# A change to a kernel

A Trainium2 kernel in raw Bass. Each change is traced through the code before it is run; then its result is given, and at the end why.

## The inputs

From the reference program:

~~~python
D_MODEL = 1024
BATCH = 1
SEQ = 256
DEPTH = 2
N_MIXERS = 2
PLE_DIM = 256
FFN_HIDDEN = ((8 * D_MODEL // 3 + 255) // 256) * 256
DA_HEADS = 8
DA_HEAD_DIM = D_MODEL // (2 * DA_HEADS)
Q_BLOCK = 128
NA_HEADS = 16
NA_HEAD_DIM = D_MODEL // NA_HEADS
GRID_W = 64
NA_KR = 8
NA_KC = 16
NORM_EPS = 1e-6
SUBLN_EPS = 1e-5
N_HEADS = 16
HEAD_DIM = D_MODEL // N_HEADS
HD = N_HEADS * HEAD_DIM
D_FF = ((8 * D_MODEL + 3 * 256 - 1) // (3 * 256)) * 256
BLOCK_Q = 128
N_A = DEPTH // 2
N_B = DEPTH - N_A
EPS = 1e-6
_drawn_inputs = setup_inputs
def setup_inputs(seed=0):
    out = dict(first_inputs(seed))
    for name, value in second_inputs(seed + 1).items():
        if name != "x":
            out[name + "_2"] = value
    return out
def setup_inputs(seed=0):
    import zlib
    import numpy as np
    out = dict(_drawn_inputs(seed))
    spreads = {}
    factors = {'norm_ple': 5.791,
     'da_lambda_k1': 8.0,
     'da_lambda_q2': 8.0,
     'na_b_qkv': 3.836,
     'attn_norm_g_2': 2.789,
     'shared_norm_g_2': 3.397,
     'shared_b_f_2': 5.372,
     'shared_k_norm_g_2': 8.0,
     'fox_q_norm_g_2': 8.0,
     'ple_norm_g_2': 8.0}
    for name, (base, spread) in spreads.items():
        noise = np.random.default_rng([zlib.crc32(name.encode()), seed]).standard_normal(out[name].shape)
        drawn = base * np.exp(spread * noise) if base else spread * noise
        out[name] = __import__('jax').numpy.asarray(drawn.astype(out[name].dtype))
    for name, factor in factors.items():
        out[name] = (out[name] * factor).astype(out[name].dtype)
    return out
~~~

## The kernel

This version passes the check below. Parts that the changes do not touch are left out, as marked.

~~~python
from contextlib import ExitStack
import math
import concourse.bass as bass
from concourse import mybir
F32 = mybir.dt.float32
F32R = mybir.dt.float32r
BF16 = mybir.dt.bfloat16
ALU = mybir.AluOpType
ACT = mybir.ActivationFunctionType
AX_X = mybir.AxisListType.X
P = 128
S = 256
T = S // P
D = 1024
KB = D // P
F = 2816
GC_COLS = 256
NG = F // GC_COLS
PD = 256
HG = 4
L_DA, L_NA, L_SB, L_FX = range(4)
LAYERS = 4
SCALE = 0.125
LAM_INIT = 0.8 - 0.6 * math.exp(-0.3 * 0)
MASKED = -1e30
RPB_ROW = 64
EPS = 1e-6
# ... lines 28 to 33 stand in the diff
    return [n for n, (k0, k1) in enumerate(X_PARTS) if k0 <= kb < k1][0]
def splits(u):
    return u + 1 + min(u + 1, 2)
def landed(u):
    return 32 * (u // RING + (u % RING > 1))
LO_AHEAD = AHEAD - 1
U_QKV = 0
QK_UNITS, V_UNITS = KB // 2, KB // 4
GROUP_UNITS = QK_UNITS + V_UNITS
# ... lines 43 to 46 left out
U_FFN = U_GU0 + 4
U_DOWN_LAST = U_FFN + 6 * (NG - 1)
U_PROJ = U_DOWN_LAST + 2
U_GATE = U_PROJ + 2
UNITS = U_GATE + KB
G_WO, G_DOWN, G_GATE, GROUPS = 4, 5, 6, 7
def outs(b, L, g):
    if b < 2:
        return GROUPS * L + g
    return (GROUPS - HG // 2) * L + (g // 2 if g < G_WO else g - HG // 2)
def count(labels):
    return {x: n + 1 for n, x in enumerate(labels)}
# ... lines 59 to 84 left out
def steps(tables, L, s, place="front"):
# ... lines 86 to 104 left out
def split_scores(L):
    return L < L_SB
# ... lines 107 to 121 left out
def halves_at(r):
    return (2 * r, 2 * r + 1)
def turn_events():
    ev = []
    for L in range(LAYERS):
        for s in range(UNITS):
# ... lines 128 to 132 left out
            if L < L_FX and s == RS_SLOT:
                ev.append(("rs", L))
            for name, j in all_steps(L, s):
                if name.startswith("turnqk") and not across(L, j):
                    ev += [("qk", L, j, t) for t in tiles_of(name)]
                elif name.startswith("turnp"):
                    t = int(name[-1])
                    ev += [("p", L, j, t, n) for n in range(len(p_blocks(L, t)) // 4)]
                elif name in ("pv0", "pv1"):
# ... lines 142 to 155 stand in the diff
ATT = count([(L, j, t) for L in range(LAYERS) for j in range(HG) for t in range(T)])
SOFT = count([(L, j, t) for L in (L_DA, L_NA, L_FX) for j in range(HG) for t in range(T)])
GAIN_MIX, GAIN_FFN, GAIN_PLE = [0, 8, 48, 56], [16, 24, 64, 72], [32, 40, 80, 88]
GAIN_SHARED, GAIN_SUB, GAIN_K, GAIN_Q, GAIN_FINAL, GAIN_ROWS = 96, 104, 105, 106, 107, 115
def halves(q):
    return q // 2, q % 2
def unit_parts(L, s):
    if s < U_WO:
        b = s % GROUP_UNITS
        kv_gain = GAIN_SHARED if L == L_FX else GAIN_MIX[L]
        if b >= QK_UNITS:
            at = kv_gain + V_UNITS * 2 * (s // GROUP_UNITS % 2) + 2 * (b - QK_UNITS)
            return [(512 * k, 512 * k + 512, at + k) for k in range(2)]
        if L == L_FX:
            return [(512 * k + 256 * x, 512 * k + 256 * x + 256, g + 2 * b + k)
                    for k in range(2) for x, g in enumerate((GAIN_MIX[L], GAIN_SHARED))]
        return [(512 * k, 512 * k + 512, GAIN_MIX[L] + 2 * b + k) for k in range(2)]
    if s < U_GU0:
        return [(0, 1024, GAIN_SUB if L == L_DA else None)]
    if s < U_DOWN_LAST:
        b = s - U_GU0 if s < U_FFN else (s - U_FFN) % 6
        if b < 4:
            return [(0, 512, GAIN_FFN[L] + 2 * b), (512, 1024, GAIN_FFN[L] + 2 * b + 1)]
        return [(0, 1024, None)]
    if s < U_GATE:
        return [(0, 1024, None)]
    return [(0, 1024, GAIN_PLE[L] + s - U_GATE)]
def build(nc, a, out):
    ctx = ExitStack()
    with ctx:
        def sb(name, shape, dt=F32):
            return ctx.enter_context(nc.sbuf_tensor(name, shape, dt))
        def ps(name, shape):
            return ctx.enter_context(nc.psum_tensor(name, shape, F32))
        def sem(name):
            return ctx.enter_context(nc.semaphore(name))
        raw = sb("raw", [P, RING, 1024])
# ... lines 193 to 200 stand in the diff
        ghi, glo = split_qg[:, 0:2, :], split_qg[:, 2:4, :]
        qklo = split_qg
        phi = sb("phi", [P, 2, S], F32R)
        plo = sb("plo", [P, 2, S], F32R)
        side = sb("side", [P, PD // P, S])
        qkv = sb("qkv", [P, 2, T, 768])
# ... lines 207 to 212 stand in the diff
        nab = sb("nab", [P, 2, 768])
        fin_gain = sb("fin_gain", [P, D])
        qk32 = fin_gain[:, :].rearrange("p (k c) -> p k c", k=4)
        ident = sb("ident", [P, P])
        gain = sb("gain", [P, GAIN_ROWS])
        spare = sb("spare", [P, D // 2])
        junk, rs_across = spare[:, :].bitcast(BF16), spare[:, 0:S]
# ... lines 220 to 222 left out
        rstd = sb("rstd", [P, len(NORMS), T])
# ... lines 224 to 248 left out
        dist = nab[:, :, 0:S]
        nfc = sb("nfc", [P, T, 16])
        rpb_rows = nab[0:120, 0, S:S + 62].rearrange("p (i c) -> p i c", i=2)
        rpb_back = nab[0:120, 1, S:S + 2 * RPB_ROW].rearrange("p (i c) -> p i c", i=2)
        rpb_dram = nc.dram_tensor("rpb_scratch", (120, 2, RPB_ROW), F32, kind="Internal").ap()
# ... lines 254 to 260 stand in the diff
        hi_done, lo_done, unit_done = sem("hi_done"), sem("lo_done"), sem("unit_done")
        acc_done = sem("acc_done")
        bank_out = [sem(f"bank_out{b}") for b in range(4)]
# ... lines 264 to 269 stand in the diff
        turn_hi = sem("turn_hi")
        turn_out = [sem(f"turn_out{b}") for b in range(2)]
        x_in, nab_in = [sem(f"x_in{t}") for t in range(T)], [sem(f"nab_in{i}") for i in range(2)]
        x_t_in, x_t_hi, x_t_lo = [sem(f"x_t_in{n}") for n in range(len(X_PARTS))], sem("x_t_hi"), sem("x_t_lo")
        gains_in, side_in, misc_in = sem("gains_in"), sem("side_in"), sem("misc_in")
        side_hi, side_lo, lam_loaded = sem("side_hi"), sem("side_lo"), sem("lam_loaded")
        gains_ready = sem("gains_ready")
        consts, zero_ready = sem("consts"), sem("zero_ready")
        scaled_ready = sem("scaled_ready")
        ss_ready, rstd_ready, fin_ready = sem("ss_ready"), sem("rstd_ready"), sem("fin_ready")
        scores_done, z_ready, mx_ready, e_ready = (sem("scores_done"), sem("z_ready"), sem("mx_ready"),
                                                   sem("e_ready"))
        p_ready = sem("p_ready")
        a_ready, sp_ready, arg_ready = sem("a_ready"), sem("sp_ready"), sem("arg_ready")
        so_ready, ro_ready = sem("so_ready"), sem("ro_ready")
        rpb_load, rpb_store = sem("rpb_load"), sem("rpb_store")
        bias_ready, rpb_in = sem("bias_ready"), sem("rpb_in")
        sq_ready, sh_ready, rh_ready = sem("sq_ready"), sem("sh_ready"), sem("rh_ready")
        lam_dot, lam_exp = sem("lam_dot"), sem("lam_exp")
        wf_g, wf_hi, wf_ready = sem("wf_g"), sem("wf_hi"), sem("wf_ready")
        f_ready, f_sp, nfc_ready, nfc_store, nfc_load = (sem("f_ready"), sem("f_sp"), sem("nfc_ready"),
                                                         sem("nfc_store"), [sem(f"nfc_load{j}") for j in range(HG)])
        act_link, dve_link, pool_link = sem("act_link"), sem("dve_link"), sem("pool_link")
        out_stored = sem("out_stored")
        def acc_wait(eng, L, g, b, last):
# ... lines 295 to 299 left out
            if own:
                eng.wait_ge(acc_done, (jobs + 3 * (GROUPS - HG)) * L + done)
            else:
                eng.wait_ge(unit_done, UNITS * L + last + 1)
        def wait_out(eng, e):
            eng.wait_ge(turn_out[e % 2], e // 2 + 1)
        def rs(L, n, t):
            i = NORM[(L, n)] - 1
            return rstd[:, i, t:t + 1]
# ... lines 309 to 320 left out
        def _(sp):
# ... lines 322 to 344 left out
            def gu_parts(L, u, b, c0):
                gate, up, at = gate_up(L)
# ... lines 347 to 352 left out
            for L in range(LAYERS):
                base = UNITS * L
                v_w = v_cols[L]
                for s in range(U_QKV, U_WO):
# ... lines 357 to 368 left out
                    else:
                        w, at = v_w
# ... lines 371 to 409 left out
        def _(pool):
# ... lines 411 to 422 left out
            def alibi(j):
                pool.wait_ge(dist_ready, T)
                for blk in range(2):
                    slope = 2.0 ** -(2 * j + blk + 1)
                    for t in range(T):
                        for par in range(2):
                            at = par * 512 + blk * 256
                            last = pool.tensor_scalar(bias[:, t, j, at:at + S], dist[:, t, :], -slope, 1.0 / SCALE,
# ... lines 431 to 467 left out
            def later_tables():
                link(pool.memset(strict[:, :], 0.0))
                link(pool.affine_select(out=strict[:, P:S], in_=strict[:, P:S], compare_op=ALU.is_gt, fill=MASKED,
                                        base=0, pattern=[[-1, P]], channel_multiplier=1))
                link(pool.memset(incl[:, :], 0.0))
                link(pool.affine_select(out=incl[:, :], in_=incl[:, :], compare_op=ALU.is_ge, fill=MASKED,
                                        base=0, pattern=[[-1, P]], channel_multiplier=1))
# ... lines 475 to 482 left out
                for r in range(2):
                    w = window[64 * r:64 * r + 64]
                    link(pool.affine_select(out=w[:, 0:48], in_=w[:, 0:48], compare_op=ALU.is_ge, fill=MASKED,
                                            base=8, pattern=[[1, 48]], channel_multiplier=-1))
                    link(pool.affine_select(out=w[:, 16:64], in_=w[:, 16:64], compare_op=ALU.is_gt, fill=MASKED,
                                            base=8 - 16, pattern=[[-1, 48]], channel_multiplier=1))
# ... lines 489 to 495 left out
            def rpb_window(t, j):
                for par in range(2):
                    b = bias[:, t, j, par * 512:par * 512 + 512].rearrange("p (r c) -> p r c", c=64)
                    last = pool.tensor_tensor(b, b, window[:, ::-1].unsqueeze(1).to_broadcast([P, 8, 64]), ALU.add)
                return last
            alibi(0)
            for L in range(LAYERS):
# ... lines 503 to 534 left out
                if L == L_DA:
# ... lines 536 to 538 left out
                    for n, (t, j) in enumerate(pieces):
# ... lines 540 to 543 left out
                        last = rpb_window(t, j)
# ... lines 545 to 549 left out
        def _(act):
# ... lines 551 to 561 left out
            def split(u, parts, turns=0):
                act.wait_ge(weights_in[u % RING], turns * 32 + landed(u))
                if not isinstance(turns, int) or u >= RING:
                    act.wait_ge(unit_done, turns * 6 + (u - RING + 1))
                for c0, c1, g in parts:
                    scale = 1.0 if g is None else gain[:, g:g + 1]
                    ins = act.activation(whi[:, u % RING, c0:c1], raw[:, u % RING, c0:c1], ACT.Copy, scale=scale)
                ins.then_inc(hi_done, 1)
# ... lines 570 to 693 left out
            def hidden_sig(L, t, bank):
                act.activation(aT[:, 0, t * 256:t * 256 + 256], bank[:, 0:256], ACT.Sigmoid, scale=rs(L, 1, t))\
                    .then_inc(sig_done, 1)
# ... lines 697 to 707 left out
            for L in range(LAYERS):
                base = UNITS * L
                for s in range(U_FFN):
# ... lines 711 to 727 left out
                    if L == 2 and s == 1:
                        act.wait_ge(bank_out[2], outs(2, L, 0))
                        act.wait_ge(bank_out[3], outs(3, L, 0))
# ... lines 731 to 740 left out
                    if L == L_SB and s == 11:
                        act.wait_ge(wf_g, 1)
                        act.activation(wfhi[:, :, :], wfg[:, :, :], ACT.Copy).then_inc(wf_hi, 1)
# ... lines 744 to 746 left out
                    if L == L_FX and s == 6:
                        act.wait_ge(nfc_store, 16)
                        act.dma_start(bias[:, 1, 0, :], nfc_dram[0:4, :].rearrange("h (a c) -> a (h c)", a=1)
                                      .to_broadcast([P, 4 * S])).then_inc(nfc_load[0], 16)
# ... lines 751 to 755 left out
                    if s == SIDE_SLOT:
                        act.wait_ge(side_in, 16 * (L + 1))
                        act.activation(phi[:, :, :], side[:, :, :], ACT.Copy).then_inc(side_hi, 1)
                g0 = 13 * L
                act.wait_ge(rstd_ready, NORM[(L, 1)])
                act.wait_ge(gu_done, g0 + 1)
# ... lines 762 to 796 stand in the diff
                        for t in range(T):
                            if t == 0:
                                act.wait_ge(gu_done, g0 + 12 + hf)
                            else:
                                act.wait_ge(unit_done, base + U_PROJ + hf + 1)
                            act.activation(z[:, t, hf * 512:hf * 512 + 512], sc[:, t, :], ACT.Copy)\
                                .then_inc(proj_out, 1)
                    if s in (U_GATE - 1, U_GATE):
                        turn_x(L, 2, halves_at(s - U_GATE + 1))
# ... lines 806 to 808 left out
                act.wait_ge(rstd_ready, NORM[(L, 2)])
                for q in range(4):
                    hf, t = halves(q)
                    acc_wait(act, L, G_GATE, q, UNITS - 1)
                    act.activation(aT[:, t, hf * 512:hf * 512 + 512], acc[q][:, :], ACT.Sigmoid,
                                   scale=rs(L, 2, t)).then_inc(gate_sig, 1)
# ... lines 815 to 817 left out
        def _(dve):
# ... lines 819 to 823 left out
            def split(u, parts, turns=0):
                dve.wait_ge(hi_done, turns * 6 + splits(u))
                for c0, c1, g in parts:
                    w, hi, lo = (x[:, u % RING, c0:c1] for x in (raw, whi, wlo))
                    if g is None:
                        ins = dve.tensor_tensor(lo, w, hi.bitcast(F32), ALU.subtract)
                    else:
                        ins = dve.scalar_tensor_tensor(out=lo, in0=w, scalar=gain[:, g:g + 1],
                                                       in1=hi.bitcast(F32), op0=ALU.mult, op1=ALU.subtract)
                ins.then_inc(lo_done, 1)
            def split_first(u):
                for k in range(2):
# ... lines 836 to 839 left out
                    dve.scalar_tensor_tensor(out=lo, in0=w, scalar=gain[:, g:g + 1], in1=hi.bitcast(F32),
                                             op0=ALU.mult, op1=ALU.subtract).then_inc(lo_done, 1)
# ... lines 842 to 845 left out
            def lo_half(label, lo, hi, src, e, turns=0, per=0):
                dve.wait_ge(turn_hi, turns * per + SPLIT[label])
                dve.tensor_tensor(lo, src, hi.bitcast(F32), ALU.subtract).then_inc(turn_out[e % 2], 1)
            def turn_x(L, n, quarters):
                for q in quarters:
                    hf, t = halves(q)
                    e = EV[("x", L, n, q)]
                    at = (slice(None), slice(4 * hf, 4 * hf + 4), slice(t * P, (t + 1) * P))
                    lo_half(("x", L, n, q), xlo[at], xhi[at],
                            tb[e % 2][:, :].rearrange("p (k c) -> p k c", k=4), e)
            def add_to_h(L, g, last, quarters):
                for q in quarters:
# ... lines 858 to 864 stand in the diff
                    c = slice(hf * 512, hf * 512 + 512)
                    dve.wait_ge(gate_sig, 4 * L + q + 1)
                    dve.wait_ge(proj_out, 4 * L + q + 1)
                    dve.tensor_tensor(aT[:, t, c], aT[:, t, c], z[:, t, c], ALU.mult).then_inc(gated, 1)
                    dve.wait_ge(gated, 4 * L + q + 1)
                    dve.tensor_tensor(h[:, t, c], h[:, t, c], aT[:, t, c], ALU.add).then_inc(bank_out[q], 1)
            def final_scaled():
                for q in range(4):
                    dve.wait_ge(bank_out[q], outs(q, 2, 0))
                for t in range(T):
                    dve.tensor_tensor(aT[:, t, :], h[:, t, :], fin_gain[:, :], ALU.mult).then_inc(scaled_ready, 1)
            def final_norm():
                dve.wait_ge(rstd_ready, NORM[(1, 3)])
                dve.wait_ge(turned, EV[("x", 2, 0, 3)] + 1)
                for t in range(T):
                    dve.scalar_tensor_tensor(out=h[:, t, :], in0=h[:, t, :], scalar=rs(1, 3, t),
                                             in1=fin_gain[:, :], op0=ALU.mult, op1=ALU.mult).then_inc(fin_ready, 1)
            def scores(L, j, t):
# ... lines 883 to 887 left out
                elif L in (L_NA, L_SB):
                    dve.wait_ge(bias_ready, HG + T)
                elif L == L_FX:
                    dve.wait_ge(bias_ready, HG + T + j + 1)
                dve.wait_ge(scores_done, ATT[(L, j, t)])
                if L == L_SB:
                    m = strict[:, S - kk:S] if t == 0 else strict[:, :]
                    scale = rs_scale[:, t:t + 1] if across(L, j) else SCALE
                    dve.scalar_tensor_tensor(out=zt, in0=src, scalar=scale, in1=m.unsqueeze(1).to_broadcast([P, 4, kk]),
                                             op0=ALU.mult, op1=ALU.add).then_inc(z_ready, 1)
                    return
                for x in range(4):
                    add, to, prod = bias[:, t, j, x * S:x * S + kk], zt[:, x, :], src[:, x, :]
                    if L == L_NA:
                        add, to, prod = (y.rearrange("p (r c) -> p r c", c=64) for y in (add, to, prod))
                        add = add[:, :, ::-1]
# ... lines 904 to 939 left out
            def attention(L, name, j):
# ... lines 941 to 990 left out
                elif name == "turnqk":
                    for t in range(T):
                        e, at = EV[("qk", L, j, t)], (slice(None), slice(None), slice(t * P, (t + 1) * P))
                        lo_half(("qk", L, j, t), qklo[at], qkT[at],
                                tb[e % 2][:, :].rearrange("p (k c) -> p k c", k=4), e)
                elif name == "headnorm":
                    for t in range(T):
                        dve.wait_ge(rh_ready, 2 * j + t + 1)
                        dve.tensor_tensor(qkv[:, B, t, 0:512].rearrange("p (x c) -> p x c", c=64),
                                          acc[t][:, :].rearrange("p (x c) -> p x c", c=64),
                                          r_h[:, t, :].unsqueeze(2).to_broadcast([P, 8, 64]), ALU.mult)\
                            .then_inc(bank_out[t], 1)
                elif name == "mask":
# ... lines 1004 to 1008 left out
                    dve.tensor_tensor(src[:, :, P:S], src[:, :, P:S], m, ALU.add).then_inc(bias_ready, 1)
# ... lines 1010 to 1015 left out
                elif name.startswith("turnp"):
                    if ("p", L, j, t, 1) in EV:
                        e = EV[("p", L, j, t, 1)]
                        dve.wait_ge(turned, e + 1)
                        dve.tensor_copy(aT[:, t, 512:1024], tb[e % 2][:, :]).then_inc(turn_out[e % 2], 1)
                elif name in ("pv0", "pv1"):
                    e = EV[("pv", L, j, t)]
                    dve.wait_ge(ro_ready, 2 * j + t + 1)
                    dve.tensor_tensor(o[:, t, :].rearrange("p (x c) -> p x c", x=2),
                                      tb[e % 2][:, 0:256].rearrange("p (x c) -> p x c", x=2),
                                      r_o[:, t, :].unsqueeze(2).to_broadcast([P, 2, P]), ALU.mult)\
                        .then_inc(turn_out[e % 2], 1)
                elif name in ("turno", "pvt"):
                    e = EV[("o", L, j)]
                    at = (slice(None), slice(2 * j, 2 * j + 2))
                    lo_half(("o", L, j), olo[at], ohi[at], tb[e % 2][:, :].rearrange("p (k c) -> p k c", k=2), e)
            def qk_scaling(L, j):
                for b in range(2) if split_scores(L) else [1]:
                    acc_wait(dve, L, j, b, GROUP_UNITS * j + QK_UNITS - 1)
# ... lines 1035 to 1052 stand in the diff
            def split_x(n):
                k0, k1 = X_PARTS[n]
                dve.wait_ge(x_t_hi, n + 1)
                dve.tensor_tensor(xlo[:, k0:k1, :], x_t[:, k0:k1, :], xhi[:, k0:k1, :].bitcast(F32), ALU.subtract)\
                    .then_inc(x_t_lo, 1)
# ... lines 1058 to 1062 left out
            for L in range(LAYERS):
                base = UNITS * L
                for s in range(U_FFN):
# ... lines 1066 to 1078 left out
                    if L < L_FX and s == RS_SLOT:
                        e = EV[("rs", L)]
                        dve.wait_ge(turned, e + 1)
                        link(dve.tensor_scalar(rs_scale[:, :], rstd[:, NORM[(L, 0)] - 1, :], SCALE, None, ALU.mult))
                        dve.tensor_copy(rs_across, tb[e % 2][:, 0:S]).then_inc(turn_out[e % 2], 1)
# ... lines 1084 to 1130 left out
                    if L == L_DA and s == GAIN_SLOT:
                        g2 = gain[:, GAIN_MIX[L_SB]:GAIN_MIX[L_SB] + KB]
                        dve.tensor_tensor(g2, g2, gain[:, GAIN_FINAL:GAIN_ROWS], ALU.mult)
                        dve.tensor_scalar(gain[:, GAIN_SUB:GAIN_SUB + 1], gain[:, GAIN_SUB:GAIN_SUB + 1],
                                          1.0 - LAM_INIT, None, ALU.mult).then_inc(gains_ready, 1)
# ... lines 1136 to 1147 left out
                    if L == L_SB and s == 8:
# ... lines 1149 to 1151 left out
                        for q in range(2):
                            ins = dve.tensor_tensor(dst[:, q], src[:, q], gg, ALU.mult)
                        ins.then_inc(wf_g, 1)
                    if L == L_SB and s == 13:
                        dve.wait_ge(wf_hi, 1)
                        dve.tensor_tensor(wflo[:, :, :], wfg[:, :, :], wfhi[:, :, :].bitcast(F32), ALU.subtract)\
                            .then_inc(wf_ready, 1)
                    if s == SIDE_SLOT:
                        dve.wait_ge(side_hi, L + 1)
# ... lines 1161 to 1190 stand in the diff
                    if s in (U_GATE - 1, U_GATE):
                        turn_x(L, 2, halves_at(s - U_GATE + 1))
                    split_ahead(L, s)
                if L + 1 < LAYERS:
                    gated_side(L, [0, 1])
# ... lines 1196 to 1202 left out
        def _(pe):
            def use(e, turns=0):
                if e >= 2:
                    pe.wait_ge(turn_out[e % 2], turns + e // 2)
            def ready(u, turns=0):
                pe.wait_ge(lo_done, turns * 6 + splits(u))
            def three(dst, xh, xl, wh, wl, first, last):
                pe.matmul(dst, xh, wh, start=first, stop=False)
                pe.matmul(dst, xh, wl, start=False, stop=False)
                return pe.matmul(dst, xl, wh, start=False, stop=last)
# ... lines 1213 to 1215 left out
            def wide_unit(L, s, kb, xh, xl, first, last, g, turns=0):
                u = UNITS * L + s
                ready(u, turns)
                for b in range(4):
                    half, t = halves(b)
                    cols = slice(half * 512, half * 512 + 512)
                    if first and outs(b, L, g):
                        pe.wait_ge(bank_out[b], outs(b, L, g))
# ... lines 1224 to 1266 left out
            def qkv_unit(L, s):
# ... lines 1268 to 1276 left out
                first, last = kb == 0, kb == KB - 2
                for t in range(T):
                    bank = 2 * half + t
                    x_wait(L, 0, s, 0, t)
                    if first and outs(bank, L, j):
                        pe.wait_ge(bank_out[bank], outs(bank, L, j))
# ... lines 1283 to 1295 left out
                ins.then_inc(unit_done, 1)
            def across_unit(L, s, j, b):
                u, first, last = UNITS * L + s, b == 0, b == QK_UNITS - 1
                for bank in range(2):
                    if first:
                        pe.wait_ge(bank_out[bank], outs(bank, L, j))
                    for k in range(2):
                        for c in range(2):
                            w0, dst = 512 * k + 256 * bank + P * c, acc[bank][:, c * S:(c + 1) * S]
                            wh, wl = whi[:, u % RING, w0:w0 + P], wlo[:, u % RING, w0:w0 + P]
                            xh, xl = xhi[:, 2 * b + k, :], xlo[:, 2 * b + k, :]
                            pe.matmul(dst, wh, xh, start=first and k == 0 and c == 0, stop=False)
                            pe.matmul(dst, wl, xh, start=False, stop=False)
                            ins = pe.matmul(dst, wh, xl, start=False, stop=last and k == 1 and c == 1)
# ... lines 1310 to 1332 stand in the diff
                u = UNITS * L + s
# ... lines 1334 to 1340 stand in the diff
                        pe.wait_ge(side_lo, L + 1)
                    for k in range(2):
                        ins = three(sc[:, t, :], phi[:, k, t * P:(t + 1) * P], plo[:, k, t * P:(t + 1) * P],
                                    whi[:, u % RING, 512 * k:512 * k + 512],
                                    wlo[:, u % RING, 512 * k:512 * k + 512], k == 0, k == 1)
                    if t == 0:
                        ins.then_inc(gu_done, 1)
                ins.then_inc(unit_done, 1)
            def turn(e, blocks, width=P):
                for n, src in enumerate(blocks):
                    rows, cols = src.shape[0], src.shape[1]
                    ins = pe.transpose(tb[e % 2][0:cols, n * rows:(n + 1) * rows], src, ident[0:rows, 0:rows])
                ins.then_inc(turned, 1)
# ... lines 1354 to 1360 left out
            def attention(L, name, j):
# ... lines 1362 to 1365 left out
                if name.startswith("turnqk"):
                    for t in tiles_of(name):
                        e = EV[("qk", L, j, t)]
                        use(e)
                        pe.wait_ge(bank_out[t], GROUPS * L + j + 1)
# ... lines 1371 to 1412 left out
                elif name in ("pv0", "pv1"):
# ... lines 1414 to 1416 left out
                    for kt in range(T):
                        pe.wait_ge(bank_out[2 + kt], outs(2 + kt, L, j) + 1)
# ... lines 1419 to 1422 left out
                    ins.then_inc(turned, 1)
                elif name == "pvt":
# ... lines 1425 to 1429 left out
                    for kt in range(T):
                        pe.wait_ge(bank_out[2 + kt], outs(2 + kt, L, j) + 1)
                    for b in range(2):
                        for k in range(T):
                            t0 = 0 if keys(L, 0) == S or k == 0 else 1
                            for q in range(2):
                                n, c = 4 * q + 2 * b + k, 512 + b * P + 64 * q
                                ins = pe.matmul(tb[e % 2][64 * q:64 * q + 64, b * S + t0 * P:b * S + S],
                                                qkv[:, B, k, c:c + 64], aT[:, t0:T, n * P:(n + 1) * P],
                                                start=(k == 0), stop=(k == T - 1))
                    ins.then_inc(turned, 1)
                elif name == "turno":
                    e = EV[("o", L, j)]
                    use(e)
# ... lines 1444 to 1461 stand in the diff
                    pe.matmul(sc[:, 0, 0:P], ident[:, :], ident[:, :], start=True, stop=True)
            pe.wait_ge(consts, 2)
            spin(11)
            for L in range(LAYERS):
                def h_start(q, L=L):
                    pe.wait_ge(bank_out[q], outs(q, L, 0))
                def h_ffn(q):
                    pe.wait_ge(bank_out[q], outs(q, L, G_WO + 1))
# ... lines 1470 to 1475 left out
                for s in range(U_FFN):
                    if L == L_FX and s in FORGET:
                        e = EV[(FORGET[s], L)]
                        use(e)
                        if FORGET[s] == "flog":
# ... lines 1481 to 1486 left out
                            ins.then_inc(turned, 1)
# ... lines 1488 to 1496 left out
                    if L < L_FX and s == RS_SLOT:
                        use(EV[("rs", L)])
                        pe.wait_ge(rstd_ready, NORM[(L, 0)])
# ... lines 1500 to 1510 left out
                    elif s < U_WO + KB - 2:
                        kb = s - U_WO
                        wait_out(pe, EV[("o", L, kb // 2)])
                        wide_unit(L, s, kb, ohi, olo, kb == 0, False, G_WO)
                    elif s < U_GU0:
                        wait_out(pe, EV[("o", L, HG - 1)])
                        wide_last(L, s, KB - 2, ohi, olo, G_WO, behind_wo)
                    else:
# ... lines 1519 to 1537 stand in the diff
                    proj_unit(L, U_PROJ + b, b)
                    turn_x(L, 2, halves_at(b), lambda q: pe.wait_ge(bank_out[q], outs(q, L, G_DOWN + 1)))
                for kb in range(KB - 2):
                    if kb in (0, 4):
                        for q in range(2):
                            wait_out(pe, EV[("x", L, 2, q + (2 if kb else 0))])
                    wide_unit(L, U_GATE + kb, kb, xhi, xlo, kb == 0, False, G_GATE)
                wide_last(L, U_GATE + KB - 2, KB - 2, xhi, xlo, G_GATE, behind_gate)
# ... lines 1546 to 1549 left out
def layouts(inputs):
# ... lines 1551 to 1560 left out
    qk = [inputs[n][0] for n in ('da_w_qkv', 'na_w_qkv', 'sb_w_qkv_2')]
    qk = [(w[:, 0:D], w[:, D:2 * D]) for w in qk] + [(inputs['fox_w_q_2'][0], inputs['shared_w_kvf_2'][:, 0:D])]
# ... lines 1563 to 1583 left out
~~~

## The check

Each version is built for the chip and then run in the instruction-level simulator with its race detector on. The run must end, and the outputs must be finite and agree with the reference within bounds. A version can fail by a data race, a semaphore race, a deadlock, NaN or inf, wrong values, a read of memory that it has not written, or a refusal by the build. The simulator fills memory that was never written with NaN and refuses most reads of bytes that still belong to an earlier tile.

## Change 1, to the kernel above

~~~diff
--- before.py
+++ after.py
@@ -28,6 +28,8 @@
 SUB_EPS = 1e-5
 RING = 6
 AHEAD = RING - 2
+def across_groups(L):
+    return (NG - 1) * L
 X_PARTS = [(0, 1), (1, 2), (2, 3), (3, 4), (4, 6), (6, 8)]
 ROWS_BEHIND = {3: 0, 4: 1}
 def x_part(kb):
@@ -142,14 +144,10 @@
                     ev.append(("pv", L, j, int(name[-1])))
                 elif name in ("turno", "pvt"):
                     ev.append(("o", L, j))
-            if U_FFN <= s < U_DOWN_LAST and (s - U_FFN) % 6 == 1:
-                ev += [("g", L, (s - U_FFN) // 6, t) for t in range(T)]
-            if s == U_DOWN_LAST - 1:
-                ev += [("g", L, NG - 1, t) for t in range(T)]
     return ev
 EV_LIST = turn_events()
 EV = {x: n for n, x in enumerate(EV_LIST)}
-SPLIT = count([x for x in EV_LIST if x[0] in ("x", "o", "g") or x[0] == "qk" and split_scores(x[1])])
+SPLIT = count([x for x in EV_LIST if x[0] in ("x", "o") or x[0] == "qk" and split_scores(x[1])])
 NORMS = [(L, n) for L in range(2) for n in range(3)] + [(1, 3)] + [(L, n) for L in range(2, 4) for n in range(3)]
 NORM = count(NORMS)
 SUMS = {x: n for n, x in enumerate(NORMS)}
@@ -193,8 +191,8 @@
         whi = sb("whi", [P, RING, 1024], F32R)
         wlo = sb("wlo", [P, RING, 1024], F32R)
         h = sb("h", [P, T, D])
-        xhi = sb("xhi", [P, KB, S], F32R)
-        xlo = sb("xlo", [P, KB, S], F32R)
+        x_both = sb("x_both", [P, 2, KB, S], F32R)
+        xhi, xlo = x_both[:, 0], x_both[:, 1]
         ohi = sb("ohi", [P, KB, S], F32R)
         olo = sb("olo", [P, KB, S], F32R)
         split_qg = sb("split_qg", [P, 4, S], F32R)
@@ -207,6 +205,8 @@
         qkT = sb("qkT", [P, 4, S], F32R)
         z = sb("z", [P, T, 1024])
         aT = sb("aT", [P, T, 1024])
+        ffn_g, ffn_sig, ffn_u, ffn_p = (aT[:, n // 2, 512 * (n % 2):512 * (n % 2) + 512]
+                                        .rearrange("p (k s) -> p k s", k=2) for n in range(4))
         bias = sb("bias", [P, T, HG, 1024])
         x_t = aT[:, :, :].rearrange("p t c -> p (t c)").rearrange("p (k s) -> p k s", s=S)
         o = sb("o", [P, T, 256])
@@ -254,7 +254,8 @@
         nfc_dram = nc.dram_tensor("nfc_scratch", (16, S), F32, kind="Internal").ap()
         acc = [ps(f"acc{b}", [P, 512]) for b in range(4)]
         sc = ps("sc", [P, 2, 512])
-        tb = [ps(f"turn{b}", [P, 512]) for b in range(2)]
+        turns_ps = ps("turn", [P, 2, 512])
+        tb = [turns_ps[:, b, :] for b in range(2)]
         weights_in = [sem(f"weights_in{i}") for i in range(RING)]
         iota_ready, dist_ready = sem("iota_ready"), sem("dist_ready")
         part_in = [sem(f"part_in{i}") for i in range(4)]
@@ -264,6 +265,9 @@
         gu_done, gu_out = sem("gu_done"), sem("gu_out")
         sig_done, gmid = sem("sig_done"), sem("gmid")
         gated = sem("gated")
+        g_turned, g_hi, g_lo = sem("g_turned"), sem("g_hi"), sem("g_lo")
+        g_low, g_sum, g_scaled, g_sig = sem("g_low"), sem("g_sum"), sem("g_scaled"), sem("g_sig")
+        u_low, gu_free, gu_mid, g_ready = sem("u_low"), sem("gu_free"), sem("gu_mid"), sem("g_ready")
         qk_hi, qk_lo, qk_bias_in = sem("qk_hi"), sem("qk_lo"), sem("qk_bias_in")
         proj_out, gate_sig = sem("proj_out"), sem("gate_sig")
         turned = sem("turned")
@@ -762,35 +766,37 @@
                 hidden_sig(L, 0, acc[0])
                 act.wait_ge(unit_done, base + U_GU0 + 4)
                 hidden_sig(L, 1, acc[1])
-                def ffn_body(i, peeled):
+                def ffn_body(i, first=False, last=False):
                     for b in range(6):
-                        if b == 1:
+                        if b == 1 and first:
+                            act.wait_ge(g_turned, L + 1)
+                            act.activation(rs_across, acc[2][:, 256:512], ACT.Copy)
                             for t in range(T):
-                                e = EV[("g", L, 0, t)]
-                                act.wait_ge(turned, i * 2 + (e + 1))
-                                act.activation(ghi[:, :, t * P:(t + 1) * P],
-                                               tb[e % 2][:, 0:256].rearrange("p (k c) -> p k c", k=2),
-                                               ACT.Copy).then_inc(turn_hi, 1)
-                        if peeled and b == 5:
-                            for t in range(T):
-                                e = EV[("g", L, NG - 1, t)]
-                                act.wait_ge(turned, e + 1)
-                                act.activation(ohi[:, 0:2, t * P:(t + 1) * P],
-                                               tb[e % 2][:, 0:256].rearrange("p (k c) -> p k c", k=2),
-                                               ACT.Copy).then_inc(turn_hi, 1)
+                                ins = act.activation(ghi[:, :, t * P:(t + 1) * P],
+                                                     acc[2 + t][:, 0:256].rearrange("p (k c) -> p k c", k=2), ACT.Copy)
+                            ins.then_inc(g_hi, 1)
+                        elif b == 1:
+                            act.wait_ge(g_ready, i + across_groups(L))
+                            act.wait_ge(unit_done, i * 6 + (base + U_FFN))
+                            act.activation(ghi, ffn_p, ACT.Copy).then_inc(g_hi, 1)
+                        if last and b == 5:
+                            act.wait_ge(g_ready, across_groups(L + 1))
+                            act.activation(ohi[:, 0:2, :], ffn_p, ACT.Copy).then_inc(g_hi, 1)
                         if b == 4:
                             act.wait_ge(gu_done, i + (g0 + 2))
-                            hidden_sig(L, 0, sc[:, 0, :])
+                            act.activation(ffn_sig, sc[:, :, S:2 * S], ACT.Copy).then_inc(g_low, 1)
                             act.wait_ge(unit_done, i * 6 + (base + U_FFN + 4))
-                            hidden_sig(L, 1, sc[:, 1, :])
-                        if peeled:
+                            act.activation(ffn_u, turns_ps[:, :, S:2 * S], ACT.Copy).then_inc(u_low, 1)
+                            act.wait_ge(g_scaled, i + (across_groups(L) + 1))
+                            act.activation(ffn_sig, ffn_g, ACT.Sigmoid).then_inc(g_sig, 1)
+                        if last:
                             split_ahead(L, U_FFN + 6 * i + b)
                         else:
-                            u = base + U_FFN + b + AHEAD
-                            split(u, unit_parts(L, U_FFN + b + AHEAD), i)
-                with act.Fori(0, NG - 2) as i:
-                    ffn_body(i, False)
-                ffn_body(NG - 2, True)
+                            split(base + U_FFN + b + AHEAD, unit_parts(L, U_FFN + b + AHEAD), i)
+                ffn_body(0, first=True)
+                with act.Fori(1, NG - 2) as i:
+                    ffn_body(i)
+                ffn_body(NG - 2, last=True)
                 for s in range(U_DOWN_LAST, UNITS):
                     if s in (U_PROJ + 1, U_GATE):
                         hf = s - U_PROJ - 1
@@ -858,7 +864,11 @@
                     hf, t = halves(q)
                     acc_wait(dve, L, g, q, last)
                     hq = h[:, t, hf * 512:hf * 512 + 512]
-                    dve.tensor_tensor(hq, acc[q][:, :], hq, ALU.add).then_inc(bank_out[q], 1)
+                    if g == G_DOWN:
+                        dve.scalar_tensor_tensor(out=hq, in0=acc[q][:, :], scalar=rs(L, 1, t), in1=hq, op0=ALU.mult,
+                                                 op1=ALU.add).then_inc(bank_out[q], 1)
+                    else:
+                        dve.tensor_tensor(hq, acc[q][:, :], hq, ALU.add).then_inc(bank_out[q], 1)
             def gated_side(L, quarters):
                 for q in quarters:
                     hf, t = halves(q)
@@ -1035,18 +1045,32 @@
                     dst = qkv[:, j % 2, b, 0:512].rearrange("p (c s) -> p c s", c=2) if split_scores(L) else qk32[:, 2:4, :]
                     dve.tensor_tensor(dst, acc[b][:, :].rearrange("p (c s) -> p c s", c=2),
                                       rs_across.unsqueeze(1).to_broadcast([P, 2, S]), ALU.mult).then_inc(bank_out[b], 1)
-            def hidden(L, banks, wait_base, turns=0, per=0):
+            def hidden(L):
                 for t in range(T):
                     sg = aT[:, 0, t * 256:t * 256 + 256]
-                    dve.wait_ge(sig_done, turns * per + (wait_base + t + 1))
-                    dve.scalar_tensor_tensor(out=sg, in0=banks[t][:, 256:512], scalar=rs(L, 1, t), in1=sg,
-                                             op0=ALU.mult, op1=ALU.mult).then_inc(gmid, 1)
+                    dve.wait_ge(sig_done, 2 * L + t + 1)
+                    dve.tensor_tensor(sg, acc[t][:, 256:512], sg, ALU.mult).then_inc(gmid, 1)
                 for t in range(T):
                     sg = aT[:, 0, t * 256:t * 256 + 256]
-                    dve.wait_ge(gmid, turns * per + (wait_base + t + 1))
-                    dve.scalar_tensor_tensor(out=aT[:, 1, t * 256:t * 256 + 256], in0=banks[t][:, 0:256],
+                    dve.wait_ge(gmid, 2 * L + t + 1)
+                    dve.scalar_tensor_tensor(out=aT[:, 1, t * 256:t * 256 + 256], in0=acc[t][:, 0:256],
                                              scalar=rs(L, 1, t), in1=sg, op0=ALU.mult, op1=ALU.mult)\
                         .then_inc(gu_out, 1)
+            def hidden_across(L, i):
+                n = across_groups(L) + 1
+                dve.wait_ge(g_low, i + n)
+                dve.tensor_tensor(ffn_g, sc[:, :, 0:S], ffn_sig, ALU.add).then_inc(g_sum, 1)
+                dve.wait_ge(g_sum, i + n)
+                dve.tensor_tensor(ffn_g, ffn_g, rs_across.unsqueeze(1).to_broadcast([P, 2, S]), ALU.mult)\
+                    .then_inc(g_scaled, 1)
+                dve.wait_ge(u_low, i + n)
+                dve.tensor_tensor(ffn_u, turns_ps[:, :, 0:S], ffn_u, ALU.add).then_inc(gu_free, 1)
+                dve.wait_ge(g_scaled, i + n)
+                dve.wait_ge(gu_free, i + n)
+                dve.tensor_tensor(ffn_u, ffn_u, ffn_g, ALU.mult).then_inc(gu_mid, 1)
+                dve.wait_ge(gu_mid, i + n)
+                dve.wait_ge(g_sig, i + n)
+                dve.tensor_tensor(ffn_p, ffn_u, ffn_sig, ALU.mult).then_inc(g_ready, 1)
             dve.memset(zeros_sb[:, :], 0.0).then_inc(zero_ready, 1)
             dve.wait_ge(zero_ready, 1)
             dve.memset(ones_sb[:, :], 1.0).then_inc(consts, 1)
@@ -1161,30 +1185,34 @@
                         dve.tensor_tensor(plo[:, :, :], side[:, :, :], phi[:, :, :].bitcast(F32), ALU.subtract)\
                             .then_inc(side_lo, 1)
                 dve.wait_ge(rstd_ready, NORM[(L, 1)])
-                hidden(L, acc, 2 * NG * L)
-                def ffn_body(i, peeled):
+                hidden(L)
+                def ffn_body(i, first=False, last=False):
                     for b in range(6):
-                        if b == 1:
+                        if b == 1 and first:
+                            dve.wait_ge(g_hi, NG * L + 1)
                             for t in range(T):
-                                e = EV[("g", L, 0, t)]
-                                at = (slice(None), slice(None), slice(t * P, (t + 1) * P))
-                                lo_half(("g", L, 0, t), glo[at], ghi[at],
-                                        tb[e % 2][:, 0:256].rearrange("p (k c) -> p k c", k=2), e, i, 2)
-                        if peeled and b == 5:
-                            for t in range(T):
-                                e = EV[("g", L, NG - 1, t)]
-                                at = (slice(None), slice(0, 2), slice(t * P, (t + 1) * P))
-                                lo_half(("g", L, NG - 1, t), olo[at], ohi[at],
-                                        tb[e % 2][:, 0:256].rearrange("p (k c) -> p k c", k=2), e)
+                                tile = slice(t * P, (t + 1) * P)
+                                ins = dve.tensor_tensor(glo[:, :, tile],
+                                                        acc[2 + t][:, 0:256].rearrange("p (k c) -> p k c", k=2),
+                                                        ghi[:, :, tile].bitcast(F32), ALU.subtract)
+                            ins.then_inc(g_lo, 1)
+                        elif b == 1:
+                            dve.wait_ge(g_hi, i + (NG * L + 1))
+                            dve.tensor_tensor(glo, ffn_p, ghi.bitcast(F32), ALU.subtract).then_inc(g_lo, 1)
+                        if last and b == 5:
+                            dve.wait_ge(g_hi, NG * (L + 1))
+                            dve.tensor_tensor(olo[:, 0:2, :], ffn_p, ohi[:, 0:2, :].bitcast(F32), ALU.subtract)\
+                                .then_inc(g_lo, 1)
                         if b == 4:
-                            hidden(L, [sc[:, t, :] for t in range(T)], 2 * NG * L + 2, i, 2)
-                        if peeled:
+                            hidden_across(L, i)
+                        if last:
                             split_ahead(L, U_FFN + 6 * i + b)
                         else:
                             split(base + U_FFN + b + LO_AHEAD, unit_parts(L, U_FFN + b + LO_AHEAD), i)
-                with dve.Fori(0, NG - 2) as i:
-                    ffn_body(i, False)
-                ffn_body(NG - 2, True)
+                ffn_body(0, first=True)
+                with dve.Fori(1, NG - 2) as i:
+                    ffn_body(i)
+                ffn_body(NG - 2, last=True)
                 for s in range(U_DOWN_LAST, UNITS):
                     if s == U_PROJ:
                         add_to_h(L, G_DOWN, U_PROJ - 1, range(4))
@@ -1310,23 +1338,37 @@
                     if last and bank == 0:
                         ins.then_inc(acc_done, 1)
                 ins.then_inc(unit_done, 1)
-            def gu_unit(L, s, b, turns=0):
+            def gu_unit(L, s, b):
                 u = UNITS * L + s
-                ready(u, turns)
+                ready(u)
                 for t in range(T):
-                    dst = acc[t][:, :] if s < U_FFN else sc[:, t, :]
                     x_wait(L, 1, s, U_GU0, t)
-                    if b == 0 and s >= U_FFN:
-                        if isinstance(turns, int) and turns == 0:
-                            pe.wait_ge(z_ready, ATT[(L, HG - 1, T - 1)])
-                        else:
-                            pe.wait_ge(gu_out, turns * 2 + (2 * NG * L + t + 1))
                     for k in range(2):
-                        ins = three(dst, xhi[:, 2 * b + k, t * P:(t + 1) * P],
+                        ins = three(acc[t][:, :], xhi[:, 2 * b + k, t * P:(t + 1) * P],
                                     xlo[:, 2 * b + k, t * P:(t + 1) * P],
                                     whi[:, u % RING, 512 * k:512 * k + 512],
                                     wlo[:, u % RING, 512 * k:512 * k + 512], b == 0 and k == 0, b == 3 and k == 1)
                     if b == 3 and t == 0:
+                        ins.then_inc(gu_done, 1)
+                ins.then_inc(unit_done, 1)
+            def gu_across(L, s, b, turns):
+                u = UNITS * L + s
+                ready(u, turns)
+                if b == 0 and isinstance(turns, int) and turns == 0:
+                    pe.wait_ge(z_ready, ATT[(L, HG - 1, T - 1)])
+                    for q in halves_at(1):
+                        wait_out(pe, EV[("x", L, 1, q)])
+                elif b == 0:
+                    pe.wait_ge(gu_free, turns + across_groups(L))
+                for c in range(4):
+                    bank = sc[:, c, :] if c < 2 else tb[c - 2]
+                    for k in range(2):
+                        w = slice(512 * k + P * c, 512 * k + P * c + P)
+                        pe.matmul(bank.rearrange("p (a s) -> p a s", a=2), whi[:, u % RING, w],
+                                  x_both[:, :, 2 * b + k, :], start=b == 0 and k == 0, stop=False)
+                        ins = pe.matmul(bank[:, 0:S], wlo[:, u % RING, w], xhi[:, 2 * b + k, :], start=False,
+                                        stop=b == 3 and k == 1)
+                    if b == 3 and c == 1:
                         ins.then_inc(gu_done, 1)
                 ins.then_inc(unit_done, 1)
             def proj_unit(L, s, half):
@@ -1334,7 +1376,7 @@
                 ready(u)
                 for t in range(T):
                     if half == 0:
-                        pe.wait_ge(gu_out, 2 * NG * L + 2 * (NG - 1) + t + 1)
+                        pe.wait_ge(gu_free, across_groups(L + 1))
                     else:
                         pe.wait_ge(proj_out, 4 * L + t + 1)
                     if t == 0 and half == 0:
@@ -1444,18 +1486,22 @@
                     for t in range(T):
                         wait_out(pe, EV[("pv", L, j, t)])
                     turn(e, [o[:, t, k * P:(k + 1) * P] for k in range(2) for t in range(T)])
-            def turn_g(L, g, wait, turns=0):
+            def turn_g(L):
                 for t in range(T):
-                    e = EV[("g", L, g, t)]
-                    use(e, turns)
-                    pe.wait_ge(gu_out, turns * 2 + (wait + t + 1))
-                    turn(e, [aT[:, 1, t * 256 + k * P:t * 256 + (k + 1) * P] for k in range(2)])
+                    pe.wait_ge(bank_out[2 + t], outs(2 + t, L, G_DOWN))
+                    pe.wait_ge(gu_out, 2 * L + t + 1)
+                    for k in range(2):
+                        pe.transpose(acc[2 + t][:, k * P:(k + 1) * P], aT[:, 1, t * 256 + k * P:t * 256 + (k + 1) * P],
+                                     ident[:, :])
+                pe.wait_ge(rstd_ready, NORM[(L, 1)])
+                for t in range(T):
+                    ins = pe.transpose(acc[2][:, S + t * P:S + (t + 1) * P],
+                                       rstd[:, NORM[(L, 1)] - 1, t:t + 1].to_broadcast([P, P]), ident[:, :])
+                ins.then_inc(g_turned, 1)
             def down_unit(L, s, b, g, first, last, turns=0):
                 gh, gl = (ohi, olo) if last is not None else (ghi, glo)
                 if b == 0:
-                    for t in range(T):
-                        e = EV[("g", L, g, t)]
-                        pe.wait_ge(turn_out[e % 2], turns + (e // 2 + 1))
+                    pe.wait_ge(g_lo, turns + (NG * L + g + 1))
                 wide_unit(L, s, b, gh, gl, first, bool(last), G_DOWN, turns)
             def spin(n):
                 for _ in range(n):
@@ -1519,19 +1565,17 @@
                         gu_unit(L, s, s - U_GU0)
                     for name, j in steps(PE_STEPS, L, s, "behind"):
                         attention(L, name, j)
-                def ffn_body(i, first=False, last=False):
+                def ffn_body(i, first=False):
                     for b in range(4):
-                        if b == 1:
-                            turn_g(L, 0, 2 * NG * L, i)
-                        gu_unit(L, U_FFN + b, b, i)
+                        if first and b == 1:
+                            turn_g(L)
+                        gu_across(L, U_FFN + b, b, i)
                     for b in range(2):
-                        if last and b == 1:
-                            turn_g(L, NG - 1, 2 * NG * L + 2 * (NG - 1))
                         down_unit(L, U_FFN + 4 + b, b, 0, first and b == 0, None, i)
                 ffn_body(0, first=True)
                 with pe.Fori(1, NG - 2) as i:
                     ffn_body(i)
-                ffn_body(NG - 2, last=True)
+                ffn_body(NG - 2)
                 for b in range(2):
                     down_unit(L, U_DOWN_LAST + b, b, NG - 1, False, b == 1)
                 for b in range(2):
~~~

### Trace

1. Hunks, in order.
 - `across_groups(L)` = 10L (F=2816, NG=11).
 - `turn_events` and `SPLIT` lose every "g" event, so `turned`, `turn_hi` and `turn_out` lose those counts.
 - `x_both` [P,2,KB,S] replaces xhi and xlo, which become views. Four 512-column views are laid on `aT`. `turns_ps` [P,2,512] replaces the two tb banks.
 - Eleven semaphores are added.
 - ACT: `ffn_body` is rewritten; trip 0 is peeled, `Fori(1, NG-2)` covers trips 1..8, and trip 9 is last.
 - DVE: `add_to_h` scales G_DOWN by rs. `hidden` drops rs on the up half. `hidden_across` is new, and `ffn_body` is rewritten.
 - PE: `gu_across` writes sc and both tb banks. `proj_unit` waits on `gu_free`, `turn_g` writes acc[2..3], and `down_unit` waits on `g_lo`.

2. Event removal: does any turn counter fall out of step? Every "g" producer (`turn(e, ...)`, the ACT `turn_hi` increments, the `lo_half` calls) leaves together with its entry in `EV_LIST` and `SPLIT`. Other labels are renumbered from the same list. `turn_g` now signals `g_turned`, not `turned`. Printed uses agree.

3. Views and space. xhi and xlo keep shape [P,KB,S], and `x_both` has the same bytes as before. PSUM is 4 acc + 2 sc + 2 turn = 8 banks. `tb[b]` is still one 512-fp32 bank, and `[:, :]` on a view is legal. Nothing grows.

4. `gu_across` arithmetic. For c=0 the bank is `sc[:, 0, :]`. `whi` [P,128] against `x_both[:, :, 2b+k, :]` [P,2,256] gives 512 columns: whi·xhi in the first half, whi·xlo in the second. `wlo`·xhi goes to `bank[:, 0:S]`. The sum of the halves is the same three products as `three`. The only start (b=0, k=0) covers the whole bank, so it sets all 512 columns and opens one group per bank. The PSUM page of the Trainium skill says a first matmul clears its bank and quadrants; no second start lands in that bank before b=3. The final stop is on half the columns, and that page says the stop flag has no observable effect on hardware.

5. Trip 0 entry to sc and tb: are old readers done? sc: `pe.wait_ge(z_ready, ATT[(L, HG - 1, T - 1)])` is kept. tb: `wait_out(pe, EV[("x", L, 1, q)])` for q=2,3, consecutive events of both parities; `turn_out` is raised by DVE after `turn_hi`, so both readers of each bank have finished. xhi and xlo are complete by the same waits plus the `x_wait` in `gu_unit`.

6. Later trips: PE trip i waits `gu_free` ≥ i+10L. `gu_free` is raised by the tb add, after `u_low` (ACT's tb read) and after `g_sum`/`g_scaled` (DVE's sc read), itself after `g_low` (ACT's sc read). Trip 1 needs 10L+1 and trip 9 needs 10L+9: one per trip, exact. `proj_unit` waits 10L+10 before rewriting sc, and `turn_x(L, 2)` follows it on PE, so tb is free as well.

7. `gu_done` per layer: 1 from `gu_unit`, 10 from `gu_across`, 2 from `proj_unit`, so 13, which is `g0`. ACT waits i+g0+2: trip 0 is 2, trip 9 is 11; projection waits g0+12+hf. It fires after c=1 while PE fills tb, which is other banks than those ACT reads. `unit_done` base+U_FFN+4+6i covers tb.

8. `g_hi` and `g_lo` per layer: 1 (trip 0) + 8 + 1 (trip 9, b=1) + 1 (b=5) = 11 = NG. DVE waits 11L+1+i, then 11(L+1). PE waits 11L+1+i, and 11L+11 for g=10. `g_ready`: ACT trip i waits i+10L, the product of trip i-1; b=5 waits 10L+10. `sig_done`, `gmid` and `gu_out` are now 2 per layer, and the waits `2*L+t+1` agree.

9. Bank use in `turn_g`: acc[2], acc[3] wait `bank_out[2+t]` ≥ 5L+3, the value `wide_unit` needs before the first down matmul. ACT reads after `g_turned`, DVE after `g_hi`, and PE's down after `g_lo`. All three engines are chained. acc[0], acc[1] are rewritten by down only after `gu_out`, itself behind `sig_done` and `gmid`. The rs copy on ACT carries no increment, but the later ghi activation raises `g_hi`; the PSUM page says ScalarE's queue is strict FIFO, so DVE's read of `rs_across` follows it.

10. Does `rs_across` collide with `junk`, the same `spare` bytes? The writers of `junk` are left out. A statistic needed for NORM (L,1) precedes `rstd_ready`, on which `turn_g` waits before `g_turned`. The next statistic, (L,2), is of h after down's `add_to_h`, behind trip 9 on DVE. No printed line lets it overlap.

11. aT reuse. Group 0 keeps its result in `aT[:, 1, 0:512]`, which becomes ffn_u. ACT writes ffn_u at b=4 after `unit_done` of U_FFN+3, and PE ran `turn_g` before unit U_FFN+1. Trip i ≥ 1: ffn_sig and ffn_u are rewritten by ACT after it waited `g_ready` at b=1, raised by their last reader. ffn_g: ACT's sigmoid read is behind `g_sig`, which DVE waits. ffn_p: ACT's read is behind `g_hi`, waited by DVE at b=1. ghi: `unit_done` i*6+base+U_FFN covers down of trip i-1; glo follows through `g_hi`. In-place steps of DVE have `g_sum`, `g_scaled`, `gu_free` and `gu_mid` between them.

12. Cycle of waits? At b=4 ACT copies gate, waits for tb, copies up, waits `g_scaled`, which DVE reaches with `g_low` alone; then `g_sig`. PE down in trip i needs units +4 and +5, which DVE splits at b=1,2, before it blocks at b=4. Unit +6 is split at b=3. ACT's wait on down of trip i-1 at b=1 needs only earlier splits. No cycle.

13. Values. Old: gate·rs·sigmoid(gate·rs)·up·rs. New: rs on up is dropped in both `hidden` and `hidden_across`, and `scalar=rs(L, 1, t)` applies it per token to the down sum, linear in the product; acc[q] has tokens on partitions, so the [P,1] scalar fits. The transposed rs broadcast puts token s at column s on every partition, matching [feature, token]. Every DVE operation has at most one PSUM tensor input.

14. Weighing: no count or bank order fails. The riskiest access is PE reusing the tb banks for up products; `wait_out` closes the entry, `gu_free` each trip and the exit. What remains is the unseen `junk` code. The forecast is a pass.

Verdict before the run: it passes the check (chance of passing: 84 in 100).

### Result

The version passed the check. It also gave the right result on a Trainium2 chip.

## Why change 1 passed

A near version failed with a data race:

~~~text
PsumBankConflict: PSUM bank conflict (core 0): Activation READ(acc2) and the earlier DVE READ(acc2) both use PSUM bank 2, partitions 0-31, and nothing orders them: the earlier instruction is DVE instruction #252 and engine Activation is only synchronized with DVE instructions through #249.
Prior Instruction I-3305 : DVE TensorCopy wait:S[g_turned]>=1 out=[dt.float32@spare_set:[[512, 128], [1, 256]]] in=[dt.float32@acc2_set+256:[[512, 128], [1, 256]]] 
Current Instruction I-1366 : ACT Activation wait:S[g_turned]>=1 out=[dt.float32r@split_qg_set:[[1024, 128], [256, 2], [1, 128]]] in=[dt.float32@acc2_set:[[512, 128], [1, 256]], 0, 1, 0] func=ActivationFunctionType.Copy 
~~~

From that version to this one:

~~~diff
--- before.py
+++ after.py
@@ -771,4 +771,5 @@
                         if b == 1 and first:
                             act.wait_ge(g_turned, L + 1)
+                            act.activation(rs_across, acc[2][:, 256:512], ACT.Copy)
                             for t in range(T):
                                 ins = act.activation(ghi[:, :, t * P:(t + 1) * P],
@@ -1189,6 +1190,4 @@
                     for b in range(6):
                         if b == 1 and first:
-                            dve.wait_ge(g_turned, L + 1)
-                            dve.tensor_copy(rs_across, acc[2][:, 256:512])
                             dve.wait_ge(g_hi, NG * L + 1)
                             for t in range(T):
~~~

Group 0's products for the first token tile and the transposed `rstd` row both land in `acc[2]`. Two reads of that bank come before the low half is formed: the copy into `rs_across` and the copy into `ghi`. Here ACT makes both, behind one `act.wait_ge(g_turned, L + 1)`, and DVE first touches `acc[2]` after `dve.wait_ge(g_hi, NG * L + 1)`. `g_hi` rises on the last of ACT's two `ghi` copies. The PSUM page calls ScalarE's queue strict FIFO, so the `rs_across` copy is behind that signal too.

The near version put the copy on DVE: `dve.wait_ge(g_turned, L + 1)` and `dve.tensor_copy(rs_across, acc[2][:, 256:512])`. Both engines then waited only on `g_turned`. The message names I-3305, a DVE read at `acc2_set+256`, and I-1366, an ACT read at `acc2_set`. The columns are disjoint, but it is one bank and nothing orders them.

The deciding rule stands in the message and on the PSUM page: two engines on one bank and quadrant collide, read against read included. Moving the copy to ACT leaves one reader until `g_hi`.

The trace in hindsight. The forecast was right. Step 9 decided it: it orders PE, ACT and DVE on acc[2] and acc[3] through `g_turned` and `g_hi`, and places the `rs_across` copy before `g_hi`. That is the order the near version lacked. Step 14 named the tb reuse as riskiest; the near run shows that the acc[2] reads were the tighter place.

Recounted and holding: 11 new semaphores, 5L+3 in step 9, 13 `gu_done` and 11 `g_hi` per layer, `gu_free` 10L+1 to 10L+10. 

Step 10 rested on left-out writers of `junk`; the passing run settles that doubt for the simulator, and the chip's right result is reported separately.

To carry over. When a change puts two results into different columns of one PSUM bank, check that reads by different engines are ordered with each other, not merely each behind the producer's semaphore.
